# A change to a kernel

A Trainium2 kernel in raw Bass. Each change is traced through the code before it is run; then its result is given, and at the end why.

## The inputs

From the reference program:

~~~python
D_MODEL = 1024
BATCH = 1
SEQ = 512
DEPTH = 2
GRID_W = 64
CTX_LEN = 256
N_MIXERS = 2
N_ATTN_LAYERS = (DEPTH + N_MIXERS - 1) // N_MIXERS
N_RET_LAYERS = DEPTH // N_MIXERS
HEAD_DIM = 64
N_HEADS = D_MODEL // HEAD_DIM
N_KV_HEADS = N_HEADS // 4
GQA_GROUP = N_HEADS // N_KV_HEADS
WINDOW = 128
ATTN_BLOCK = 128
ATTN_PROJ = (N_HEADS + 2 * N_KV_HEADS) * HEAD_DIM
RET_HEADS = D_MODEL // 256
RET_QK_DIM = D_MODEL // RET_HEADS
RET_V_DIM = 2 * D_MODEL // RET_HEADS
RET_VWIDTH = 2 * D_MODEL
RET_CHUNK = 128
RET_PROJ = 2 * D_MODEL + 2 * RET_VWIDTH
D_FF = -(-8 * D_MODEL // (3 * 256)) * 256
ROPE_BASE = 10000.0
EPS = 1e-6
NEG_INF = -1e30
HY_WIDTH = D_MODEL // 4
HY_GROUPS = 4
ATT_WIDTH = D_MODEL // 2
ATT_HEADS = 4
ATT_HEAD_DIM = ATT_WIDTH // (2 * ATT_HEADS)
POOL_WINDOWS = (2, 4, 8, 16)
POOL_WIDTH = D_MODEL - HY_WIDTH - ATT_WIDTH
POOL_GROUP = POOL_WIDTH // len(POOL_WINDOWS)
IN_WIDTH = 3 * HY_WIDTH + 3 * ATT_WIDTH + POOL_WIDTH
ROPE_THETA = 500000.0
def setup_inputs(seed=0):
    out = dict(first_inputs(seed))
    for name, value in second_inputs(seed + 1).items():
        if name != "x":
            out[name + "_2"] = value
    return out
def setup_inputs(seed=0):
    import zlib
    import numpy as np
    out = dict(_drawn_inputs(seed))
    spreads = {}
    factors = {'norm1_g': 4.291,
     'norm2_g': 4.164,
     'attn_q_norm': 8.0,
     'attn_k_norm': 8.0,
     'attn_sink': 8.0,
     'ret_gn_g': 6.874,
     'hy_conv_b_2': 3.981,
     'hy_fb1_2': 5.807,
     'hy_freq1_2': 5.002,
     'hy_fb2_2': 4.341,
     'hy_freq2_2': 5.056,
     'att_lq1_2': 8.0,
     'att_lk1_2': 4.78,
     'att_lk2_2': 9.41,
     'att_subln_g_2': 3.531,
     'pool_b_2': 7.455,
     'pool_scale_2': 3.926,
     'moe_bgc_2': 5.582,
     'moe_bgf_2': 28.236,
     'ple_bg_2': 27.55,
     'att_lq2_2': 3.278}
    for name, (base, spread) in spreads.items():
        noise = np.random.default_rng([zlib.crc32(name.encode()), seed]).standard_normal(out[name].shape)
        drawn = base * np.exp(spread * noise) if base else spread * noise
        out[name] = jnp.asarray(drawn.astype(out[name].dtype))
    for name, factor in factors.items():
        out[name] = (out[name] * factor).astype(out[name].dtype)
    return out
~~~

## The kernel

This version passes the check below. Parts that the changes do not touch are left out, as marked.

~~~python
import math
from contextlib import ExitStack
import numpy as np
import concourse.bass as bass
from concourse import mybir
from concourse.alu_op_type import AluOpType as ALU
F32 = mybir.dt.float32
F32R = mybir.dt.float32r
ACT = mybir.ActivationFunctionType
AX = mybir.AxisListType
P = 128
D = 1024
S = 512
L = 256
# ... lines 15 to 26 left out
NB = 13056
# ... lines 28 to 36 left out
for _n, _w in (("cc", 16), ("ada_b", 96), ("n1", 16), ("n2", 16), ("qn", 1), ("kn", 1), ("sink", 16), ("dl", 8),
# ... lines 38 to 58 left out
    def then_inc(self, sem, by):
        return self
# ... lines 61 to 64 left out
    def wait_ge(self, sem, value):
        if self.met.get(sem.name, 0) < value:
            self.met[sem.name] = value
            if self.e is not None:
                self.e.wait_ge(sem, value)
    def matmul(self, o, w, x, first, last):
        return NOTHING if self.e is None else self.e.matmul(o, w, x, start=first, stop=last)
    def transpose(self, o, x, ident):
        return NOTHING if self.e is None else self.e.transpose(o, x, ident)
    def activation(self, *a, **k):
        return NOTHING if self.e is None else self.e.activation(*a, **k)
    def tensor_copy(self, *a):
        return NOTHING if self.e is None else self.e.tensor_copy(*a)
    def tensor_tensor(self, *a):
        return NOTHING if self.e is None else self.e.tensor_tensor(*a)
# ... lines 80 to 100 left out
        return 0 if self.e is None else self.e.value_load(x, min_val=low, max_val=high)
# ... lines 102 to 106 left out
    def done(self, *events, by=1):
        self.n += by
        for event in events:
            self.table[event] = self.n
        return self.sem, by
    def mark(self, event):
        self.table[event] = self.n
    def at(self, event):
        return self.sem, self.value(event)
    def value(self, event):
        return self.table[event] if self.sure else self.table.get(event, 0)
    def now(self):
        return self.sem, self.n
class Ring:
    def __init__(self, aps):
        self.aps, self.n, self.place, self.back, self.before = aps, 0, {}, {}, ()
# ... lines 123 to 128 left out
    def of(self, name):
        return self.aps[self.place.get(name, 0) % len(self.aps)]
# ... lines 131 to 133 left out
    def give(self, name, *counts):
        self.back[self.place.get(name, -1)] = counts
    def behind(self, name, q):
        return self.back.get(self.place[name] + 1 + q - len(self.aps), ())
def build(nc, io, out):
    ctx = ExitStack()
    with ctx:
# ... lines 141 to 152 left out
        BF = sb("BF", [P, NB])
# ... lines 154 to 157 left out
        IDT = sb("IDT", [P, P])
        MEAN = {n: sb(f"MEAN{n}", [P, P]) for n in (128, 512, 1024)}
        BD64 = sb("BD64", [P, P])
        SM = sb("SM", [P, 1100])
# ... lines 162 to 166 left out
        HD = nc.dram_tensor("placed_in", (NBLK * P, D), F32, kind="Internal").ap()
        OD = nc.dram_tensor("placed_out", (NBLK * P, D), F32, kind="Internal").ap()
# ... lines 169 to 181 left out
        XP = [(0, 0, S), (1, S, L)]
        XO = XP[:1]
        pe_done, act_done, dve_done, pool_done = (signal("s_" + n) for n in ("pe", "act", "dve", "pool"))
# ... lines 185 to 188 left out
        ada_in = [signal(f"l_a{z}") for z in range(12)]
        bank = ring([PS[:, i, :] for i in range(8)])
        small = [0]
        def sm(n):
# ... lines 193 to 195 left out
            return SM[:, a:a + n]
        def scr(i, n=512):
            return SCR[:, i, 0:n]
        def pc(name, a=0, n=1):
            c = PCOLS[name][0] + a
            return PRM[:, c:c + n]
        EPS6, EPS5, ONE = sm(1), sm(1), sm(1)
        class Weights:
            def __init__(self):
                n = len(UNITS)
                self.raw_aps = [RAW[:, i, :] for i in range(2)] + [BF[:, 6824 + 1024 * i:7848 + 1024 * i] for i in range(3)]
# ... lines 207 to 262 left out
        def hi_upto(act, event):
            while W.high < W.open["act"]:
# ... lines 265 to 274 left out
                act.activation(hi, W.raw_aps[W.raw[u]], ACT.Copy).then_inc(*act_done.done(("hi", u)))
# ... lines 276 to 305 left out
        def act_constants(act, name, place, at, event):
            src = io[name]
            act.dma_start(BF[:, at:at + src.shape[1]], src).then_inc(*const_in[place].done(event, by=16))
        def take_bank(pe, name, n=512):
            o = bank.take(name)[:, 0:n]
            for count in bank.empty(name):
                pe.wait_ge(*count)
            return o
        def pe_project(pe, key, kt, parts, x, ready=None):
            outs = [take_bank(pe, key + (j,), n) for j, _, n in parts]
# ... lines 316 to 331 left out
        def pe_outputs(pe, key, kt, parts, x, ready, order=None):
            order = order or range(kt)
            outs = [[take_bank(pe, key + (m, j), n) for j, _, n in parts] for m in range(2)]
# ... lines 335 to 361 left out
        def pe_tokens(pe, key, tl, us):
            j, c = (0, tl * P) if tl < 4 else (1, (tl - 4) * P)
            o = take_bank(pe, key)
# ... lines 365 to 386 left out
        def pe_mean(pe, s, j, n):
            o = take_bank(pe, ("mean", s, j), n)
# ... lines 389 to 402 left out
            dve.wait_ge(*dve_done.now())
        def dve_norm(dve, s, k, j, n, A, B, *counts):
            h = h_ring.take(("h", s, k, j))[:, 0:n]
            for count in (*h_ring.empty(("h", s, k, j)), *counts):
                dve.wait_ge(*count)
            r = sq_ring.of(("rr", s, j))[:, 0:n]
            dve.scalar_tensor_tensor(h, XS[j][:, k, :], A[:, k:k + 1], r, ALU.mult, ALU.mult).then_inc(
                *dve_done.done(("h", s, k, j)))
            if k == 7:
                sq_ring.give(("rr", s, j), dve_done.now())
        def dve_norm_lo(dve, s, k, j, n, B):
            if k % 2:
                return
            h = h_ring.of(("h", s, k, j))[:, 0:n]
            dve.wait_ge(*dve_done.at(("h", s, k, j)))
            dve.wait_ge(*act_done.at(("hi", s, k, j)))
            dve.scalar_tensor_tensor(HS[j].lo[:, k, :], h, B[:, k:k + 1], HS[j].hf[:, k, :], ALU.add, ALU.subtract).then_inc(
                *dve_done.done(("lo", s, k, j)))
            h_ring.give(("h", s, k, j), dve_done.now())
        def act_norm(act, s, k, j, n, B):
            h = h_ring.of(("h", s, k, j))[:, 0:n]
            act.wait_ge(*dve_done.at(("h", s, k, j)))
            act.activation(HS[j].hi[:, k, :], h, ACT.Identity, bias=B[:, k:k + 1]).then_inc(*act_done.done(("hi", s, k, j)))
            if k % 2:
                act.wait_ge(*act_done.now())
                act.activation(h, h, ACT.Identity, bias=B[:, k:k + 1]).then_inc(*act_done.done(("hb", s, k, j)))
        def pool_norm(pool, s, k, j, n):
            if k % 2 == 0:
                return
            h = h_ring.of(("h", s, k, j))[:, 0:n]
            pool.wait_ge(*act_done.at(("hb", s, k, j)))
            pool.tensor_tensor(HS[j].lo[:, k, :], h, HS[j].hf[:, k, :], ALU.subtract).then_inc(
                *pool_done.done(("lo", s, k, j)))
            h_ring.give(("h", s, k, j), pool_done.now())
        def free_h(eng, s):
            eng.wait_ge(*pe_done.at(("h used", s)))
        def rms_pe(pe, s, parts):
            for j, _, n in parts:
                pe_mean(pe, s, j, n)
        def rms_act(act, s, parts, B, before):
            for j, _, n in parts:
                act_root(act, s, j, n, EPS6)
            free_h(act, before)
            for j, _, n in parts:
                for k in range(8):
                    act_norm(act, s, k, j, n, B[:, 8 * j:8 * j + 8])
        def rms_dve(dve, s, parts, A, B, before):
            for j, _, n in parts:
                dve_root(dve, s, j, n)
            free_h(dve, before)
            for j, _, n in parts:
                for k in range(8):
                    dve_norm(dve, s, k, j, n, A[:, 8 * j:8 * j + 8], B[:, 8 * j:8 * j + 8])
                    dve_norm_lo(dve, s, k, j, n, B[:, 8 * j:8 * j + 8])
        def rms_pool(pool, s, parts, before):
            free_h(pool, before)
            for j, _, n in parts:
                for k in range(8):
                    pool_norm(pool, s, k, j, n)
        def dve_residual(dve, s, m, parts, gate, before):
            for j, _, n in parts:
                dve.wait_ge(*pe_done.at((s, "out", m, j)))
                if before is not None:
                    dve.wait_ge(*dve_done.at(("x", before, j, m)))
                x = XS[j][:, m, :]
                dve.scalar_tensor_tensor(x, bank.of((s, "out", m, j))[:, 0:n], gate(j, m), x, ALU.mult, ALU.add).then_inc(
                    *dve_done.done(("x", s, j, m)))
                bank.give((s, "out", m, j), dve_done.now())
        RING = [BF[:, i * 1024:i * 1024 + 1024] for i in range(12)]
# ... lines 472 to 477 stand in the diff
        def sp_ada(sp):
            load_unit(sp, 0)
            load_unit(sp, 1)
            for m in range(48):
                if m >= 12:
                    sp.wait_ge(*pe_done.at(("ada", m - 12)))
                sp.dma_start(RING[m % 12], io["ada0"][m]).then_inc(*ada_in[m % 12].done(("ada", m), by=16))
                if m in (16, 20, 24):
                    load_unit(sp, 2 + (m - 16) // 4)
        def sp_ada1(sp, m):
            sp.wait_ge(*(dve_done.at(("ada1", m - 6)) if m >= 6 else dve_done.at("attention over")))
            sp.dma_start(RING1[m % 6], io["ada1"][m]).then_inc(*ada_in[m % 6].done(("ada1", m), by=16))
        def pe_ada(pe):
# ... lines 491 to 508 stand in the diff
            act.dma_start(XF[:, :], io["xt"]).then_inc(*x_in.done("x", by=16))
            act.wait_ge(*prm_in.at("all"))
            act.wait_ge(*dve_done.at("constants"))
            act.activation(cact, pc("cc", 0, 16), ACT.Silu).then_inc(*act_done.done("cact"))
            act.activation(IDR[:, :], IDT[:, :], ACT.Copy).then_inc(*act_done.done("idr"))
            for k in range(8):
# ... lines 515 to 529 stand in the diff
            A, B = AB[i][q // 3]
            dve.scalar_tensor_tensor(A[:, 8 * j:8 * j + 8], mods[i][:, j, 8 * (q + 1):8 * (q + 2)], 1.0,
                                     pc("n2" if q else "n1", 8 * i, 8), ALU.add, ALU.mult).then_inc(*dve_done.done())
            dve.tensor_copy(B[:, 8 * j:8 * j + 8], mods[i][:, j, 8 * q:8 * q + 8]).then_inc(*dve_done.done(("AB", i, q)))
        def dve_ada(dve):
            dve.memset(EPS6, 1e-6).then_inc(*dve_done.done())
            dve.memset(EPS5, 1e-5).then_inc(*dve_done.done())
            dve.memset(ONE, 1.0).then_inc(*dve_done.done())
            for n in MEAN:
                dve.memset(MEAN[n][:, :], 1.0 / n).then_inc(*dve_done.done())
            dve.memset(BD64[:, :], 0.0).then_inc(*dve_done.done())
            dve.wait_ge(*dve_done.now())
            dve.memset(BD64[0:64, 0:64], 1.0 / 64).then_inc(*dve_done.done())
            dve.memset(BD64[64:128, 64:128], 1.0 / 64).then_inc(*dve_done.done("constants"))
            dve.wait_ge(*prm_in.at("all"))
            for k in range(8):
# ... lines 546 to 559 stand in the diff
            dve.wait_ge(*dve_done.now())
# ... lines 561 to 571 stand in the diff
            dve_scales(dve, 0, 3, 1)
        def dve_ada1(dve, m):
            dve.wait_ge(*const_in["c_f"].at("crow"))
            dve.wait_ge(*act_done.at("crow"))
            dve.wait_ge(*ada_in[m % 6].at(("ada1", m)))
            for j in range(2 if m < 16 else 1):
                if m:
                    dve.wait_ge(*dve_done.at(("ada1", m - 1, min(j, 1 if m < 17 else 0))))
                dve.tensor_tensor_reduce(DUMP[j], RING1[m % 6], CROW[:, j, :], 1.0, 0.0, ALU.mult, ALU.add,
                                         mods[1][:, j, m:m + 1]).then_inc(*dve_done.done(("ada1", m), ("ada1", m, j)))
            if m == 47:
                dve.wait_ge(*dve_done.now())
                for j, n in ((0, 48), (1, 16)):
                    dve.tensor_tensor(mods[1][:, j, 0:n], mods[1][:, j, 0:n], pc("ada_b", 48, n), ALU.add).then_inc(
                        *dve_done.done())
                dve.wait_ge(*dve_done.now())
                dve_scales(dve, 1, 0, 0)
                dve_scales(dve, 1, 0, 1)
                dve_scales(dve, 1, 3, 0)
        def pool_ada(pool):
            lo_upto(pool, "pool", "start")
            for j, _, n in XP:
                for k in range(8):
                    pool_norm(pool, "att", k, j, n)
        COS, SIN = BF[:, 0:512], BF[:, 512:1024]
        MSK = BF[:, 1024:1280].rearrange("p (a b) -> p a b", a=2)
        kD = BF[:, 1280:4352].rearrange("p (a t) -> p a t", a=4)
        vD = BF[:, 4352:5888].rearrange("p (a g d) -> p a g d", a=6, g=4)
        qT = [BF[:, 5888 + 1536 * i:7424 + 1536 * i].rearrange("p (a t) -> p a t", a=2) for i in range(2)]
        PR = ring([BF[:, 8960 + 640 * i:9600 + 640 * i] for i in range(6)])
        OP = [Pair(12288, 4, S), Pair(16384, 4, L)]
        nsink = sm(16)
        mx, nm, ss, es, rs = sm(8), sm(8), sm(8), sm(8), sm(8)
        def hn(i, role, j):
            a = 2304 * (i % 2) + 768 * ("sq", "q1", "rr").index(role)
            flat = SCR[:, :, :].rearrange("p a b -> p (a b)")
            return flat[:, a:a + S] if j == 0 else flat[:, a + S:a + T_ALL]
        HEADS = [("k", m) for m in range(2)] + [("q", 2 * g + m) for g in range(4) for m in range(2)]
        def head_dst(key, j):
            what, m = key
            if what == "k":
                return hn(m, "q1", j)
            c0, n = ((0, S), (S, L))[j]
            return qT[m // 2 % 2][:, m % 2, c0:c0 + n]
        def pe_head(pe, key):
            pe_project(pe, key, 8, XP, h_pair, h_ready("att"))
        def pe_head_mean(pe, key):
            i = HEADS.index(key)
            for j, _, n in XP:
                o = take_bank(pe, ("hm", key, j), n)
                pe.wait_ge(*act_done.at(("hsq", key, j)))
                pe.matmul(o, BD64[:, :], hn(i, "sq", j), True, True).then_inc(*pe_done.done(("hm", key, j)))
        def act_head(act, key):
            i = HEADS.index(key)
            for j, _, n in XP:
                hi_upto(act, key + (j,))
                act.wait_ge(*pe_done.at(key + (j,)))
                if i >= 2:
                    act.wait_ge(*(pool_done if j == 0 else dve_done).at(("head", HEADS[i - 2], j)))
                act.activation(hn(i, "sq", j), bank.of(key + (j,))[:, 0:n], ACT.Square).then_inc(
                    *act_done.done(("hsq", key, j)))
        def act_head_root(act, key):
            i = HEADS.index(key)
            for j, _, n in XP:
                act.wait_ge(*pe_done.at(("hm", key, j)))
                act.activation(hn(i, "rr", j), bank.of(("hm", key, j))[:, 0:n], ACT.Sqrt, bias=EPS6).then_inc(
                    *act_done.done(("hrr", key, j)))
                bank.give(("hm", key, j), act_done.now())
        def act_keys(act, m):
            for j, c0, n in XP:
                act.wait_ge(*(pool_done if j == 0 else dve_done).at(("head", ("k", m), j)))
                for g in range(2):
                    for h2 in range(2):
                        act.activation(kD[64 * h2:64 * h2 + 64, 2 * m + g, c0:c0 + n],
                                       hn(m, "q1", j)[64 * g:64 * g + 64, :], ACT.Copy).then_inc(*act_done.done())
            act_done.mark(("keys", m))
        def dve_head(dve, key):
            i = HEADS.index(key)
            for j, _, n in XP:
# ... lines 651 to 656 left out
                dve.tensor_scalar(hn(i, "q1", j), bank.of(key + (j,))[:, 0:n], pc("kn" if key[0] == "k" else "qn"), None,
                                  ALU.mult).then_inc(*dve_done.done(("hq1", key, j)))
                bank.give(key + (j,), dve_done.now())
        def dve_head_root(dve, key):
            i = HEADS.index(key)
            for j, _, n in XP:
# ... lines 663 to 714 left out
        def pe_values(pe, g, blk):
# ... lines 716 to 727 left out
            for jt in range(len(keys)):
# ... lines 729 to 733 left out
                for hh in range(4):
                    pe.wait_ge(*pool_done.at(("p", g, 4 * blk + hh)))
                    t = pe.transpose(tb[:, hh * P:(hh + 1) * P], PR.of(("p", g, 4 * blk + hh))[:, jt * P:(jt + 1) * P],
                                     IDT[:, :])
# ... lines 738 to 774 left out
        def pe_att_out(pe, g):
            a = 2 * (g % 2)
            for m in range(8):
                pe_project(pe, ("att", "out", g, m), 2, XP, lambda k, j: OP[j].pair(a + k),
                           lambda k, j: [pool_done.at(("o", g, b)) for b in (range(4) if j == 0 else (4, 5))])
            pe_done.mark(("o used", g))
        def act_att(act):
# ... lines 782 to 784 left out
            for tl in range(6):
                hi_upto(act, ("vt", tl))
                act.wait_ge(*pe_done.at(("vt", tl)))
                act.activation(vD[:, tl, :, :], bank.of(("vt", tl))[:, 0:256].rearrange("p (g d) -> p g d", g=4),
                               ACT.Copy).then_inc(*act_done.done(("v", tl)))
# ... lines 790 to 809 left out
        def act_exp(act, g, it):
# ... lines 811 to 819 left out
            act.activation(es[:, c:c + 1], pc("sink", h), ACT.Exp, bias=nm[:, c:c + 1]).then_inc(
                *act_done.done(("es", g, it)))
        def act_values(act, g, blk):
            n = 2 + span(blk)[2] // P
            for jt in range(1, n, 2):
# ... lines 825 to 828 left out
                act.activation(o, PS[:, 4, :], ACT.Copy).then_inc(*act_done.done(("pT", g, blk, jt)))
# ... lines 830 to 835 left out
            act.activation(sv[64:128], av[:, :, 1, :], ACT.Copy).then_inc(*act_done.done())
            act.activation(sv[0:64], av[:, :, 0, :], ACT.Copy).then_inc(*act_done.done(("acc", g, blk)))
# ... lines 838 to 841 left out
            act.activation(o.hi[:, a:a + 2, c:c + P], sv, ACT.Copy).then_inc(*act_done.done(("ohi", g, blk)))
        def act_att_out(act, g):
            for m in range(8):
                hi_upto(act, ("att", "out", g, m, 1))
                if g == 3:
                    for j, _, n in XP:
                        act_square(act, "ff0", m, j, n, XS[j][:, m, :], dve_done.at(("x", "att", 3, j, m)))
        def dve_att(dve):
            dve.tensor_scalar(nsink, pc("sink", 0, 16), -1.0, None, ALU.mult).then_inc(*dve_done.done())
# ... lines 851 to 907 left out
        def dve_att_out(dve, g):
            for m in range(8):
                for j, _, n in XP:
# ... lines 911 to 915 left out
                    dve.scalar_tensor_tensor(x, bank.of(key)[:, 0:n], mods[0][:, j, 16 + m:17 + m], x, ALU.mult, ALU.add
# ... lines 917 to 920 left out
            if g == 3:
                for j, _, n in XP:
# ... lines 923 to 958 left out
        ZERO = BF[:, 12544:13056]
# ... lines 960 to 973 left out
        def act_ff(act, s, i, parts, before, following, square):
            rms_act(act, s, parts, AB[i][1][1], before)
            for c, nf in enumerate(CHUNKS):
                for f in range(nf):
# ... lines 978 to 988 left out
                    for j, _, n in parts:
# ... lines 990 to 993 left out
                        act.activation(A_PAIR[j].hi[:, f, :], act_ring.of((s, c, f, j))[:, 0:n], ACT.Copy).then_inc(
# ... lines 995 to 1006 left out
        def dve_ff(dve, s, i, parts, before, before_x, following, square):
            rms_dve(dve, s, parts, AB[i][1][0], AB[i][1][1], before)
            for c, nf in enumerate(CHUNKS):
# ... lines 1010 to 1020 left out
                for m in range(8):
                    for j, _, n in parts:
# ... lines 1023 to 1026 left out
                        dve.scalar_tensor_tensor(x, bank.of(key)[:, 0:n], mods[i][:, j, 40 + m:41 + m], x, ALU.mult, ALU.add
# ... lines 1028 to 1058 left out
        RC = BF[:, 0:1024].rearrange("p (a t) -> p a t", a=2)
        RS = BF[:, 1024:2048].rearrange("p (a t) -> p a t", a=2)
        DIF = BF[:, 2048:2944]
        qR = BF[:, 2944:3968].rearrange("p (a t) -> p a t", a=2)
        kR = BF[:, 3968:5504].rearrange("p (a t) -> p a t", a=2)
        vR = BF[:, 5504:8576].rearrange("p (a t) -> p a t", a=6)
        ST = BF[:, 8576:11648].rearrange("p (a t) -> p a t", a=6)
        M1 = BF[:, 11648:12544]
# ... lines 1067 to 1076 left out
        def pe_ret(pe):
            rms_pe(pe, "ret", XP)
            for h in range(4):
                for isk, m in ret_qk():
                    parts = XP if isk else XO
# ... lines 1082 to 1088 left out
                for j in range(6):
                    o = take_bank(pe, ("rs", h, j))
# ... lines 1091 to 1095 left out
                for e in range(4):
                    o = take_bank(pe, ("ro", h, e))
# ... lines 1098 to 1104 left out
                o = take_bank(pe, ("rmean", h))
# ... lines 1106 to 1110 left out
                o = take_bank(pe, ("rvar", h))
# ... lines 1112 to 1121 left out
        def act_ret(act):
            rms_act(act, "ret", XP, AB[1][0][1], "ff0")
            act.wait_ge(*dve_done.at("e1"))
            act.activation(e2, e1, ACT.Exp).then_inc(*act_done.done("e2"))
            for h in range(4):
# ... lines 1127 to 1134 left out
                for isk, m in ret_qk():
                    hi_upto(act, ("rqk", h, isk, m, 0))
                    if isk:
# ... lines 1138 to 1140 left out
                        act.activation(kR[:, m, S:T_ALL], bank.of(("rqk", h, 1, m, 1))[:, 0:L], ACT.Copy).then_inc(
                            *act_done.done(("rqk", h, 1, m, 1)))
                        bank.give(("rqk", h, 1, m, 1), act_done.now())
                for half in range(2):
                    for tl in range(6):
# ... lines 1146 to 1149 left out
                        act.activation(vR[:, tl, half * 256:half * 256 + 256], bank.of(("rv", h, half, tl))[:, 0:256],
                                       ACT.Copy).then_inc(*act_done.done(("rv", h, half, tl)))
                        bank.give(("rv", h, half, tl), act_done.now())
                hi_upto(act, ("rv", h, 1, 5))
                for e in range(4):
# ... lines 1155 to 1157 left out
                    act.activation(OS[e], bank.of(("ro", h, e)), ACT.Copy).then_inc(*act_done.done(("ro", h, e)))
# ... lines 1159 to 1179 left out
                for e in range(4):
# ... lines 1181 to 1183 left out
                    act.activation(YP.hi[:, e, :], OS[e], ACT.Copy).then_inc(*act_done.done(("ry", h, e)))
# ... lines 1185 to 1188 left out
        def dve_ret(dve):
            rms_dve(dve, "ret", XP, AB[1][0][0], AB[1][0][1], "ff0")
            dl = pc("dl", 0, 8)
# ... lines 1192 to 1221 left out
            for h in range(4):
# ... lines 1223 to 1256 left out
                for e in range(4):
                    dve.wait_ge(*act_done.at(("rsq", h, e)))
                    dve.scalar_tensor_tensor(OS[e], OS[e], pc("gn", 4 * h + e), RR, ALU.mult, ALU.mult).then_inc(
# ... lines 1260 to 1264 left out
                for m in range(8):
# ... lines 1266 to 1269 left out
                    dve.scalar_tensor_tensor(x, bank.of(key), mods[1][:, 0, 16 + m:17 + m], x, ALU.mult, ALU.add).then_inc(
# ... lines 1271 to 1275 left out
        def pool_ret(pool):
            rms_pool(pool, "ret", XP, "ff0")
            for h in range(4):
                pool.wait_ge(*act_done.at(("M1", h)))
                pool.tensor_tensor(M1[:, 384:512], M1[:, 384:512], IDT[:, :], ALU.add).then_inc(*pool_done.done())
# ... lines 1281 to 1305 left out
        def pe_layer_norm(pe, s):
            o = take_bank(pe, ("mu", s))
# ... lines 1308 to 1310 left out
        def pe_variance(pe, s):
            o = take_bank(pe, ("mean", s, 0))
# ... lines 1313 to 1339 left out
        def ln_parts(name, i):
            a = 8 * i if name != "ln0" else 0
            return pc(name + "g", a, 8), pc(name + "b", a, 8)
        def h_stage(i):
            return "ln0" if i == 0 else ("ln2", 0)
        COS2, SIN2 = BF[:, 0:512], BF[:, 512:1024]
        ICN = BF[:, 1024:2048].rearrange("p (a t) -> p a t", a=2)
        ALT = BF[:, 2048:2049]
        pw, lq, wg = BF[:, 2056:2312], BF[:, 2312:2568], BF[:, 2568:2728]
        VK = BF[:, 2728:6824].rearrange("p (a b c) -> p a b c", a=4, b=2)
        q2 = BF[:, 6824:8872].rearrange("p (a t) -> p a t", a=4)
        k2 = BF[:, 8872:10920].rearrange("p (a t) -> p a t", a=4)
        vv = BF[:, 10920:12968].rearrange("p (a t) -> p a t", a=4)
        WIN = BF[:, 6824:8872].rearrange("p (a t) -> p a t", a=4)
        ZT = BF[0:33, 8872:9384]
        fws = BF[0:33, 9384:9448], BF[0:64, 9448:9512]
        fw3 = BF[0:64, 9512:10024]
# ... lines 1357 to 1362 left out
        rn, la, subg = SM[:, 488:490], SM[:, 490:494], SM[:, 494:495]
        nlam = la[:, 3:4]
        mx2, nm2, ss2, rs2 = (SM[:, 496 + 4 * k:500 + 4 * k] for k in range(4))
        vn = SM[:, 512:1024]
# ... lines 1367 to 1396 left out
        def pe_mix(pe, i):
# ... lines 1398 to 1400 left out
            for m in range(6):
# ... lines 1402 to 1404 left out
                elif m < 5:
                    if m == 1:
                        take_bank(pe, ("fsum", i))
# ... lines 1408 to 1416 left out
            for c in range(2):
                for k in range(4):
                    o = take_bank(pe, ("vkT", i, c, k))
                    pe.wait_ge(*dve_done.at(("vT", i)))
                    pe.transpose(o[:, 0:P], vT[:, c, k * P:k * P + P], IDT[:, :]).then_inc(*pe_done.done(("vkT", i, c, k)))
            for c in range(2):
                pe_project(pe, ("pu", i, c), 8, XO, h_pair)
            for c in range(2):
                o = take_bank(pe, ("pw", i, c))
# ... lines 1426 to 1431 left out
        def pe_hidden(pe, i, z, x):
            o = take_bank(pe, ("fh", i, z))
# ... lines 1434 to 1436 left out
        def pe_filter(pe, i, k):
            o = take_bank(pe, ("fk", i, k))
# ... lines 1439 to 1452 left out
        def pe_transform(pe, i):
            pe.wait_ge(*act_done.at(("vk", i)))
            pe.wait_ge(*pool_done.at(("vk", i, 3)))
            o = take_bank(pe, ("alt", i))
# ... lines 1457 to 1459 left out
            for m in range(4):
                u = next_unit(pe)
                for cs in range(2):
                    o = take_bank(pe, ("ft", i, m, cs))
# ... lines 1464 to 1466 left out
            hb = [take_bank(pe, ("hb", i, c)) for c in range(2)]
# ... lines 1468 to 1503 left out
        def pe_values2(pe, i, h):
# ... lines 1505 to 1511 left out
            for j in range(4):
# ... lines 1513 to 1515 left out
                for q in range(4):
                    pe.wait_ge(*dve_done.at(("mix", i, 4 * h + q)))
                    t = pe.transpose(tb[:, q * P:q * P + P], AR[(4 * h + q) % 8][:, j * P:j * P + P], IDT[:, :])
# ... lines 1519 to 1525 left out
        def act_put(act, i, k, x, *counts):
            for count in counts:
                act.wait_ge(*count)
            act.activation(Y2.hi[:, k, :], x, ACT.Copy).then_inc(*act_done.done(("y", i, k)))
        def act_mix(act, i):
            act.wait_ge(*const_in["c_a"].at(("c_2", i)))
            act.activation(WG[:, 0, :], wg, ACT.Copy).then_inc(*act_done.done(("wg", i)))
            act.wait_ge(*zero_out.at("all"))
            act_hidden(act, i, 0)
            for m in range(6):
                hi_upto(act, ("u", i, m, 0))
                act.wait_ge(*pe_done.at(("u", i, m, 0)))
                act.activation(uh[:, m, 1:513], bank.of(("u", i, m, 0)), ACT.Copy).then_inc(*act_done.done(("u", i, m)))
# ... lines 1539 to 1546 left out
            for half in range(2):
                for tl in range(4):
# ... lines 1549 to 1551 left out
                    act.activation(vv[:, tl, half * 256:half * 256 + 256], bank.of(key)[:, 0:256], ACT.Copy).then_inc(
# ... lines 1553 to 1555 left out
            for c in range(2):
                for k in range(4):
                    o = bank.of(("vkT", i, c, k))[:, 0:P]
                    act.wait_ge(*pe_done.at(("vkT", i, c, k)))
                    act.activation(VK[:, k, 0, c * P:c * P + P], o, ACT.Copy).then_inc(*act_done.done())
                    act.activation(VK[:, k, 1, c * P:c * P + P], o, ACT.Copy).then_inc(*act_done.done(("vk", i)))
# ... lines 1562 to 1567 left out
            act.activation(vn[0:1, :], bank.of(("alt", i))[0:1, :], ACT.Copy).then_inc(*act_done.done(("vn", i)))
            bank.give(("alt", i), act_done.now())
            for m in range(4):
                for cs in range(2):
                    act.wait_ge(*dve_done.at(("ft", i, m - 2) if m >= 2 else ("pm", i, 1)))
                    act.wait_ge(*pe_done.at(("ft", i, m, cs)))
                    act.activation(FTV[m % 2][:, 256 * cs:256 * cs + 256], bank.of(("ft", i, m, cs))[:, 0:256], ACT.Copy
# ... lines 1575 to 1609 left out
        def act_rot(act, i, m, x):
# ... lines 1611 to 1616 left out
            act.activation(rot_set(m)[0], x, ACT.Copy).then_inc(*act_done.done(("qk", i, m)))
# ... lines 1618 to 1620 left out
        def act_values2(act, i, h):
            for j in range(4):
                if j % 2:
# ... lines 1624 to 1626 left out
                    act.activation(AT2[1], PS[:, 1, :], ACT.Copy).then_inc(*act_done.done(("aT", i, h, j)))
# ... lines 1628 to 1631 left out
            act.activation(o, PS[:, 7, :], ACT.Copy).then_inc(*act_done.done(("oc", i, h)))
# ... lines 1633 to 1639 left out
        def dve_mix(dve, i):
# ... lines 1641 to 1666 left out
            for c in range(6):
                w = [pc("cw", 18 * i + 6 * k + c) for k in range(3)]
                o = x0[:, c, :] if c < 2 else CONV
                dve.wait_ge(*act_done.at(("u", i, c)))
                dve.tensor_scalar(o, uh[:, c, 0:512], w[0], pc("cb", 6 * i + c), ALU.mult, ALU.add).then_inc(*dve_done.done())
# ... lines 1672 to 1705 left out
            for c in range(2):
# ... lines 1707 to 1711 left out
                dve.scalar_tensor_tensor(o, vT[:, c, :], pc("hb", 2 * i + c), o, ALU.mult, ALU.add).then_inc(*dve_done.done())
                own()
                dve.tensor_tensor(o, o, x0[:, c, :], ALU.mult).then_inc(*dve_done.done(("y", i, c)))
            for z in range(2):
                dve.tensor_tensor_reduce(SM[:, 1028:1092], lq[:, 128 * z:128 * z + 64], lq[:, 128 * z + 64:128 * z + 128],
# ... lines 1717 to 1722 left out
            dve.tensor_scalar(subg, pc("sub", i), 1.0 - lam, None, ALU.mult).then_inc(*dve_done.done())
# ... lines 1724 to 1726 left out
                    for m in qk_tiles(("before", it)):
# ... lines 1728 to 1735 left out
                    for m in qk_tiles(("after", it)):
# ... lines 1737 to 1775 left out
        def dve_hidden(dve, i, z):
            a, k = HID[z]
            fb, fr = pc(("fb1", "fb2")[z], i)[0:64, :], pc(("fr1", "fr2")[z], i)[0:64, :]
# ... lines 1779 to 1797 left out
        def dve_pooling(dve, i, c):
# ... lines 1799 to 1832 left out
            dve.tensor_scalar(y, bank.of(("pw", i, c)), pc("pb", 2 * i + c), pc("psc", 2 * i + c), ALU.add, ALU.mult).then_inc(
# ... lines 1834 to 1890 left out
        LTB = BF[:, 12072:12072 + 128 + 15 * NBLK]
# ... lines 1892 to 1894 left out
        LGT = SM[:, 512:592].rearrange("p (a c) -> p a c", a=4)
        def region(a, n):
            return SM[:, a + 128:a + 128 + n]
# ... lines 1898 to 1901 left out
        M1s, M2s, CM, QQ = (SM[:, c:c + 64] for c in (832, 896, 960, 1024))
        NBL, TOT, ZZ = SM[:, 512:528], SM[:, 576:592], [SM[:, 528:552], SM[:, 552:576]]
        pos = SM[:, 512:520]
        sig_ring = ring([scr(0), scr(1), scr(2), scr(3)])
        TOK = BF[:, 2728:6824].rearrange("p (a f) -> p a f", a=4)
# ... lines 1907 to 1911 left out
        def act_embed(act, i, m):
# ... lines 1913 to 1918 left out
            act.activation(s, bank.of(key), ACT.Sigmoid, bias=pc("pleb", 8 * i + m)).then_inc(*act_done.done(("sg", i, m)))
# ... lines 1920 to 1933 left out
        def pe_route(pe, i):
            s = ("ln1", i)
            o = take_bank(pe, ("lg", i))
# ... lines 1937 to 1942 left out
            o = take_bank(pe, ("lgT", i))
            pe.wait_ge(*act_done.at(("lg", i)))
            for tl in range(4):
                t = pe.transpose(o[:, 20 * tl:20 * tl + 20], LGS[0:20, tl * P:tl * P + P], IDT[0:20, 0:20])
# ... lines 1947 to 1949 left out
            o = take_bank(pe, ("pl", i))
# ... lines 1951 to 1955 left out
            for tl in range(4):
                for z in range(2):
                    o = take_bank(pe, ("tk", i, tl, z))
# ... lines 1959 to 1970 left out
        def act_route(act, i):
            act.wait_ge(*pe_done.at(("lg", i)))
            act.activation(LGS[0:20, :], bank.of(("lg", i))[0:20, :], ACT.Copy).then_inc(*act_done.done(("lg", i)))
# ... lines 1974 to 1976 left out
            for z in range(2):
                act.wait_ge(*const_in[f"pt{z}"].at(("pt", i)))
                act.activation(PT.hi[:, z, :], PTS[z], ACT.Copy).then_inc(*act_done.done(("pt", i, z)))
# ... lines 1980 to 1998 left out
        def act_tokens(act, i, tl):
            act.wait_ge(*pe_done.at(("tk", i, tl, 1)))
            act.activation(TOK[:, tl, 512:1024], bank.of(("tk", i, tl, 1)), ACT.Copy).then_inc(*act_done.done(("tk", i, tl)))
            bank.give(("tk", i, tl, 1), act_done.now())
        def dve_route(dve, i):
# ... lines 2004 to 2027 left out
            for tl in range(4):
                tt(LGT[:, tl, :], lgp[:, tl, :], pc("mb", 20 * i, 20), ALU.add)
# ... lines 2030 to 2129 left out
        XB = [BF[:, 10024 + 1024 * z:11048 + 1024 * z] for z in range(2)]
# ... lines 2131 to 2134 left out
        def pe_turn_block(pe, i, n):
            for z in range(2):
                o = take_bank(pe, ("xt", i, n, z))
                pe.wait_ge(*xb_in[n % 2].at(("xb", i, n)))
                for q in range(4):
                    t = pe.transpose(o[:, q * P:q * P + P], XB[n % 2][:, (4 * z + q) * P:(4 * z + q + 1) * P], IDT[:, :])
                t.then_inc(*pe_done.done(("xt", i, n, z)))
        def pe_way_in(pe, i, n):
            o = take_bank(pe, ("wi", i, n))
# ... lines 2144 to 2150 left out
        def pe_way_out(pe, i, n):
            o = take_bank(pe, ("at", i, n))
            pe.wait_ge(*dve_done.at(("av", i, n)))
            for q in range(2):
                t = pe.transpose(o[:, q * P:q * P + P], HV[n % 2][:, q * P:q * P + P], IDT[:, :])
# ... lines 2156 to 2158 left out
            o = [take_bank(pe, ("eo", i, n, z)) for z in range(2)]
# ... lines 2160 to 2165 left out
        def pe_experts(pe, i):
# ... lines 2167 to 2172 left out
            mu = take_bank(pe, ("mu", s))
# ... lines 2174 to 2178 left out
            for tl in range(4):
                for z in range(2):
# ... lines 2181 to 2185 left out
                    for k in range(4):
                        t = pe.transpose(o[:, k * P:k * P + P], TOK[:, 2 * (tl % 2), (4 * z + k) * P:(4 * z + k + 1) * P],
                                         IDT[:, :])
# ... lines 2189 to 2201 left out
        def act_turn_block(act, i, n):
            for z in range(2):
# ... lines 2204 to 2206 left out
                act.activation(XTP[n % 2].hi[:, 4 * z:4 * z + 4, :], bank.of(("xt", i, n, z)).rearrange("p (k t) -> p k t", k=4),
                               ACT.Copy).then_inc(*act_done.done(("xt", i, n, z)))
# ... lines 2209 to 2222 left out
        def act_way_out(act, i, n):
# ... lines 2224 to 2226 left out
            act.activation(ATP[n % 2].hi[:, :, :], bank.of(("at", i, n))[:, 0:256].rearrange("p (k t) -> p k t", k=2), ACT.Copy
# ... lines 2228 to 2236 left out
            act.activation(OB[n % 2][:, 0:512], bank.of(("eo", i, n, 0)), ACT.Copy).then_inc(*act_done.done(("ob", i, n)))
# ... lines 2238 to 2241 left out
        def act_experts(act, i):
# ... lines 2243 to 2247 left out
            for tl in range(4):
                g = 2 * (tl % 2)
                act.wait_ge(*got_in[g].at(("g", i, tl)))
                act.activation(TOK[:, g, :], TOK[:, g, :], ACT.Copy, scale=w1[:, tl:tl + 1]).then_inc(
# ... lines 2252 to 2279 left out
            dve.tensor_tensor(a.lo[:, :, :], bank.of(("at", i, n))[:, 0:256].rearrange("p (k t) -> p k t", k=2), a.hf[:, :, :],
                              ALU.subtract).then_inc(*dve_done.done(("at", i, n)))
# ... lines 2282 to 2307 left out
        def pe_program(pe):
# ... lines 2309 to 2311 left out
            pe_ff(pe, "ff0", 0, XP, "ret")
# ... lines 2313 to 2320 left out
        def act_program(act):
# ... lines 2322 to 2326 left out
            act.activation(BF[:, 9088:11136], BF[:, 9088:11136], ACT.Silu).then_inc(*act_done.done("crow"))
            act_ff(act, "ff0", 0, XP, "att", "ret", True)
# ... lines 2329 to 2345 left out
        def dve_program(dve):
# ... lines 2347 to 2349 left out
            dve_ff(dve, "ff0", 0, XP, "att", "att", "ret", True)
# ... lines 2351 to 2364 left out
        def pool_program(pool):
            pool_ada(pool)
            pool_att(pool)
            pool_ff(pool, "ff0", 0, XP, "att")
# ... lines 2369 to 2384 left out
        for _ in range(2):
# ... lines 2386 to 2398 left out
def shape_constants():
# ... lines 2400 to 2433 left out
    win2 = np.concatenate([win, wb], 1).reshape(4, P, 512).transpose(1, 0, 2).reshape(P, 2048)
# ... lines 2435 to 2446 left out
    z[0:33] = np.concatenate([tl, np.cos(wpos * bands), -np.sin(wpos * bands)], 1).T
# ... lines 2448 to 2457 left out
    c["dft"] = np.stack(blocks).reshape(4, 8, P, P).transpose(0, 2, 1, 3).reshape(4, P, 1024).astype(f)
    IC, IS = C * (2 / 1024), Sn * (2 / 1024)
    IC[0] = 1 / 1024
    IS[0] = np.where(t % 2 == 0, 1, -1) / 1024
    c["idft"] = np.stack([IC, IS]).reshape(4, 2, P, S).transpose(0, 2, 1, 3).reshape(4, P, 1024).astype(f)
    lower = np.where(p[:, None] < p[None], 1.0 / P, 0.0)
    c["c_m"] = np.concatenate([lower, np.repeat(np.arange(NBLK), 15)[None] + np.zeros((P, 1))], 1).astype(f)
    return {k: np.ascontiguousarray(x) for k, x in c.items()}
def _units(blocks):
    return blocks.reshape(-1, UB, P, P).transpose(0, 2, 1, 3).reshape(-1, P, UB * P)
def _mk(w):
    k, m = w.shape
    return w.reshape(k // P, P, m // P, P).transpose(2, 0, 1, 3).reshape(-1, P, P)
def _out(w, order=None):
    b = _mk(w).reshape(8, -1, P, P)
    if order:
        b = b[:, list(order)]
    return np.concatenate([b[0, :-1], b[1, :-1], b[0, -1:], b[1, -1:], b[2:].reshape(-1, P, P)], 0)
def _km(w):
    k, m = w.shape
    return w.reshape(k // P, P, m // 256, 2, P).transpose(2, 0, 3, 1, 4).reshape(-1, P, P)
def _cols(v):
    return v.reshape(-1, P).T
def _rows(v):
    return np.broadcast_to(v.reshape(1, -1), (P, v.size))
def _top(v):
    o = np.zeros((P, v.shape[1]), v.dtype)
    o[:v.shape[0]] = v
    return o
def layouts(a):
    g = {}
    cat = np.concatenate
    g["xt"] = cat([a[n][0].T.reshape(8, P, -1).transpose(1, 0, 2).reshape(P, -1) for n in ("x", "ctx")], 1)
    cols = {
        "cc": np.stack([_cols(a["c"][0]), _cols(a["c_ctx"])], 2).reshape(P, 16),
        "ada_b": cat([_cols(a["ada_b"][i]) for i in range(2)], 1),
        "n1": _cols(a["norm1_g"]), "n2": _cols(a["norm2_g"]),
        "qn": np.tile(a["attn_q_norm"][0], 2)[:, None], "kn": np.tile(a["attn_k_norm"][0], 2)[:, None],
        "sink": _rows(a["attn_sink"][0]), "dl": _rows(a["ret_decay_logit"][0]),
        "gn": _cols(a["ret_gn_g"][0]),
        "ln0g": _cols(a["ln0_g_2"]), "ln0b": _cols(a["ln0_b_2"]),
        "ln1g": _cols(a["ln1_g_2"]), "ln1b": _cols(a["ln1_b_2"]),
        "ln2g": _cols(a["ln2_g_2"]), "ln2b": _cols(a["ln2_b_2"]),
        "cw": _cols(a["hy_conv_w_2"]), "cb": _cols(a["hy_conv_b_2"]), "hb": _cols(a["hy_bias_2"]),
        "fr1": _top(a["hy_freq1_2"].T), "fb1": _top(a["hy_fb1_2"].T),
        "fr2": _top(a["hy_freq2_2"].T), "fb2": _top(a["hy_fb2_2"].T),
        "sub": a["att_subln_g_2"].T,
        "pb": _cols(a["pool_b_2"]), "psc": _cols(a["pool_scale_2"]), "pleb": _cols(a["ple_bg_2"]),
        "mb": cat([_rows(a[n][i]) for i in range(2) for n in ("moe_bgc_2", "moe_bgf_2")], 1),
    }
    prm = np.zeros((P, NPRM), np.float32)
    for n, (at, w) in PCOLS.items():
        prm[:, at:at + w] = cols[n]
    g["prm"] = prm
    g["crow"] = _rows(cat([a["c"][0], a["c_ctx"]], 0))
    qkv = a["attn_w_qkv"][0]
    wo = a["attn_w_o"][0]
    g["att"] = _units(cat([_mk(qkv[:, 1024:1280]), _km(qkv[:, 1280:1536]), _mk(qkv[:, 0:256]),
                           *[b for g_ in range(4) for b in (
                               [_mk(qkv[:, 256 * g_ + 256:256 * g_ + 512])] if g_ < 3 else []) + [
                               _mk(wo[256 * g_:256 * g_ + 256])]]], 0))
    r, wo = a["ret_w_qkvg"][0], a["ret_w_o"][0]
    g["ret"] = _units(cat([b for h in range(4) for b in (
        _mk(r[:, 256 * h:256 * h + 256]), _mk(r[:, 1024 + 256 * h:1280 + 256 * h]),
        _km(r[:, 2048 + 512 * h:2560 + 512 * h]), _mk(r[:, 4096 + 512 * h:4608 + 512 * h]),
        _out(wo[512 * h:512 * h + 512]))], 0))
    wgs = [cat([a["moe_wgc_2"][i], a["moe_wgf_2"][i]], 1).reshape(8, P, 20) for i in range(2)]
    pws = np.zeros((2, 2, 2, 64, 2, 64), np.float32)
    for h in range(2):
        pws[:, :, h, :, h, :] = a["pool_w_2"].reshape(2, 2, 2, 64, 64)[:, :, h]
# ... lines 2528 to 2534 stand in the diff
            blocks += [_mk(w[:, 2 * P * f0:2 * P * (f0 + nf)]), _out(a["ffn_w_out"][i][P * f0:P * (f0 + nf)])]
            f0 += nf
        g[f"ff{i}"] = _units(cat(blocks, 0))
        w = a["w_in_2"][i]
        qk = [w[:, a_ + P * h:a_ + P * h + P] for h in range(4) for a_ in (768, 1280)]
        g[f"win{i}"] = _units(cat([_mk(w[:, 0:768]), *[_mk(z) for z in qk[0:2]], _km(w[:, 1792:2304]),
                                   _mk(w[:, 2304:2560])], 0))
        g[f"wqk{i}"] = _units(cat([_mk(z) for z in qk[2:]], 0))
        g[f"wout{i}"] = _units(_out(a["w_out_2"][i], OUT_ORDER))
        wg_, wp = _mk(a["ple_wg_2"][i]).reshape(8, 8, P, P), _mk(a["ple_wp_2"][i]).reshape(8, 2, P, P)
        g[f"ple{i}"] = _units(cat([wg_, wp], 1).reshape(-1, P, P))
        w = cat([a["moe_w1_2"][i], a["moe_w3_2"][i]], 2).reshape(16, 4, 2, P, 512).transpose(0, 1, 3, 2, 4)
        g[f"moe{i}"] = cat([w.reshape(16, 4, P, 1024), a["moe_w2_2"][i].reshape(16, 2, P, 1024)], 1).reshape(
            16 * EU, P, 1024)
        g[f"pt{i}"] = a["p_2"][i, 0].T.reshape(2, P, S).transpose(1, 0, 2)
        g[f"c_2{i}"] = cat([c2["c_2"], pws[i].reshape(2, P, P).transpose(1, 0, 2).reshape(P, 256),
                            *[_rows(a[n][i]) for n in ("att_lq1_2", "att_lk1_2", "att_lq2_2", "att_lk2_2")],
                            wgs[i].transpose(1, 0, 2).reshape(P, 160)], 1)
        g[f"c_f{i}"] = cat([c2["c_f"], _top(a["hy_fw1_2"][i]), _top(a["hy_fw2_2"][i]), _top(a["hy_fw3_2"][i])], 1)
    g.update({k: v for k, v in c2.items() if k not in ("c_2", "c_f")})
    return {k: np.ascontiguousarray(v) for k, v in g.items()}
def kernel(**inputs):
    import numpy as _np
    import concourse.bacc as _bacc
    from concourse.bass_utils import run_bass_kernel_spmd as _run
    a = {k: _np.asarray(v) for k, v in inputs.items()}
    nc = _bacc.Bacc("TRN2", target_bir_lowering=False, num_devices=1)
    arrays, io = {}, {}
    for name, v in layouts(a).items():
        arrays[f"in_{name}"] = v
        io[name] = nc.dram_tensor(f"in_{name}", v.shape, mybir.dt.from_np(v.dtype), kind="ExternalInput").ap()
    out = nc.dram_tensor("out_0", (P, 8, S), F32, kind="ExternalOutput").ap()
    build(nc, io, out)
    r = _run(nc, [arrays], core_ids=[0])
    got = r.results[0]["out_0"]
    return got.transpose(2, 1, 0).reshape(1, S, D)
~~~

## The check

Each version is built for the chip and then run in the instruction-level simulator with its race detector on. The run must end, and the outputs must be finite and agree with the reference within bounds. A version can fail by a data race, a semaphore race, a deadlock, NaN or inf, wrong values, a read of memory that it has not written, or a refusal by the build. The simulator fills memory that was never written with NaN and refuses most reads of bytes that still belong to an earlier tile.

## Change 1, to the kernel above

~~~diff
--- before.py
+++ after.py
@@ -472,6 +472,7 @@
         RING1 = [BF[:, 2944 + i * 1024:3968 + i * 1024] for i in range(6)]
         CROW = BF[:, 9088:11136].rearrange("p (j k) -> p j k", j=2)
         DUMP = SCR[:, 4:6, :].rearrange("p a b -> p (a b)"), SCR[:, 6:8, :].rearrange("p a b -> p (a b)")
+        ADA = [BF[:, 12288:12800], SM[:, 512:1024]]
         cact = sm(16)
         mods = [sm(96).rearrange("p (j m) -> p j m", j=2) for _ in range(2)]
         AB = [[(sm(16), sm(16)) for _ in range(2)] for _ in range(2)]
@@ -491,18 +492,27 @@
             pe.wait_ge(*prm_in.at("all"))
             pe.wait_ge(*dve_done.at("constants"))
             pe.wait_ge(*act_done.at("cact"))
-            for c in range(6):
+            for c in range(12):
                 o = take_bank(pe, ("ada", c))
-                for q in range(8):
-                    m = 8 * c + q
-                    pe.wait_ge(*ada_in[m % 12].at(("ada", m)))
-                    for k in range(8):
-                        t = pe.matmul(o[:, 2 * q:2 * q + 2], RING[m % 12][:, k * P:k * P + P], cact[:, 2 * k:2 * k + 2],
-                                      k == 0, k == 7)
-                    t.then_inc(*pe_done.done(("ada", m)))
-                if c == 1:
+                for q in range(4):
+                    r = 4 * c + q
+                    pe.wait_ge(*ada_in[r % 12].at(("ada", r)))
+                    u = RING[r % 12].rearrange("p (k c) -> p k c", k=2)
+                    pe.matmul(o[0:2, :], cact[:, 4 * q:4 * q + 2], u[:, 0, :], q == 0, False)
+                    pe.matmul(o[0:2, :], cact[:, 4 * q + 2:4 * q + 4], u[:, 1, :], False, q == 3).then_inc(
+                        *pe_done.done(("ada", r)))
+                if c:
+                    pe_ada_turn(pe, c - 1)
+                if c == 4:
                     rms_pe(pe, "att", XP)
                     pe_done.mark(("h used", "start"))
+            pe_ada_turn(pe, 11)
+        def pe_ada_turn(pe, c):
+            o = take_bank(pe, ("adaT", c))
+            pe.wait_ge(*act_done.at(("ada", c)))
+            for q in range(4):
+                t = pe.transpose(o[:, 2 * q:2 * q + 2], ADA[c % 2][0:2, q * P:q * P + P], IDT[0:2, 0:2])
+            t.then_inc(*pe_done.done(("adaT", c)))
         def act_start(act):
             act.dma_start(PRM[:, :], io["prm"]).then_inc(*prm_in.done(by=16))
             act.dma_start(IDT[:, :], io["ident"]).then_inc(*prm_in.done("all", by=16))
@@ -515,15 +525,25 @@
                 for j, _, n in XP:
                     act_square(act, "att", k, j, n, XS[j][:, k, :], x_in.at("x"))
             hi_upto(act, "start")
+        def act_ada_row(act, c):
+            act.wait_ge(*pe_done.at(("ada", 4 * c + 3)))
+            if c >= 2:
+                act.wait_ge(*pe_done.at(("adaT", c - 2)))
+            act.activation(ADA[c % 2][0:2, :], bank.of(("ada", c))[0:2, :], ACT.Copy).then_inc(*act_done.done(("ada", c)))
+            bank.give(("ada", c), act_done.now())
         def act_ada(act):
             act_start(act)
+            for c in range(5):
+                act_ada_row(act, c)
             for j, _, n in XP:
                 act_root(act, "att", j, n, EPS6)
             B = AB[0][0][1]
             act.wait_ge(*dve_done.at(("AB", 0, 0)))
-            for j, _, n in XP:
-                for k in range(8):
+            todo = [(k, j, n) for j, _, n in XP for k in range(8)]
+            for c in range(5, 12):
+                for k, j, n in todo[3 * (c - 5):3 * (c - 4)]:
                     act_norm(act, "att", k, j, n, B[:, 8 * j:8 * j + 8])
+                act_ada_row(act, c)
             act.wait_ge(*pe_done.at(("ada", 37)))
             act_constants(act, "c_l0", "c_a", 0, "c_l0")
         def dve_scales(dve, i, q, j):
@@ -546,14 +566,14 @@
                 for j, _, n in XP:
                     dve_add(dve, "att", k, j, n)
             def turned(c):
-                dve.wait_ge(*pe_done.at(("ada", 8 * c + 7)))
+                dve.wait_ge(*pe_done.at(("adaT", c)))
                 for j in range(2):
-                    v = bank.of(("ada", c))[:, 0:16].rearrange("p (m j) -> p j m", j=2)[:, j, :]
-                    dve.tensor_tensor(mods[0][:, j, 8 * c:8 * c + 8], v, pc("ada_b", 8 * c, 8), ALU.add).then_inc(
+                    v = bank.of(("adaT", c))[:, 0:8].rearrange("p (m j) -> p j m", j=2)[:, j, :]
+                    dve.tensor_tensor(mods[0][:, j, 4 * c:4 * c + 4], v, pc("ada_b", 4 * c, 4), ALU.add).then_inc(
                         *dve_done.done())
-                bank.give(("ada", c), dve_done.now())
-            turned(0)
-            turned(1)
+                bank.give(("adaT", c), dve_done.now())
+            for c in range(4):
+                turned(c)
             dve.wait_ge(*dve_done.now())
             dve_scales(dve, 0, 0, 0)
             dve_scales(dve, 0, 0, 1)
@@ -561,11 +581,11 @@
             A, B = AB[0][0]
             for j, _, n in XP:
                 dve_root(dve, "att", j, n)
-            for j, _, n in XP:
-                for k in range(8):
+            todo = [(k, j, n) for j, _, n in XP for k in range(8)]
+            for c in range(4, 12):
+                for k, j, n in todo[3 * max(c - 5, 0):3 * max(c - 4, 0)]:
                     dve_norm(dve, "att", k, j, n, A[:, 8 * j:8 * j + 8], B[:, 8 * j:8 * j + 8])
                     dve_norm_lo(dve, "att", k, j, n, B[:, 8 * j:8 * j + 8])
-            for c in range(2, 6):
                 turned(c)
             dve.wait_ge(*dve_done.now())
             dve_scales(dve, 0, 3, 0)
@@ -2528,7 +2548,7 @@
     c2 = shape_constants()
     for i in range(2):
         w = a["ada_w"][i]
-        g[f"ada{i}"] = w.T.reshape(48, P, D) if i else w.reshape(8, P, 48, P).transpose(2, 1, 0, 3).reshape(48, P, D)
+        g[f"ada{i}"] = w.T.reshape(48, P, D) if i else w.reshape(4, 2, P, 12, 512).transpose(3, 0, 2, 1, 4).reshape(48, P, D)
         w = a["ffn_w_in"][i].reshape(D, 2, NF, P).transpose(0, 2, 1, 3).reshape(D, 2 * DFF)
         f0, blocks = 0, []
         for nf in CHUNKS:
~~~

### Trace

1. The diff in order.
 - `ADA`: two row buffers, BF 12288:12800 and SM 512:1024.
 - `pe_ada`: 12 chunks of 4 units replace 6 chunks of 8. The output is `o[0:2, :]` of a bank, and `rms_pe` moves from c == 1 to c == 4.
 - `pe_ada_turn`: four transposes into a bank named ("adaT", c).
 - `act_ada_row`: PSUM row to ADA. Five calls come before the roots and seven are interleaved with the norms.
 - `turned`: reads ("adaT", c), 4 columns of mods at a time.
 - DVE loop: norms in threes between the `turned` calls.
 - `layouts`: ada0 gets a new order.

2. Does the data order match the product? `w.reshape(4, 2, P, 12, 512)` splits the input index as (q, kk, p) and the output index as (c, col). `transpose(3, 0, 2, 1, 4)` gives (c, q, p, kk, col), so unit r = 4c+q holds [P, 2, 512]. `u[:, 0, :]` is input block k = 2q, and its stationary operand `cact[:, 4 * q:4 * q + 2]` is columns 2k and 2k+1. `u[:, 1, :]` is k = 2q+1 with columns 4q+2 and 4q+3. The "cc" table stacks c and c_ctx on the last axis, so column 2k+j is stream j. At c = 11, q = 3, r is 47. The values agree.

3. Is the accumulation group sound? `q == 0` starts only the first of eight matmuls, and the second of each pair has False. The bank holds one group of [2, 512] fp32, exactly 2 KiB. Moving width 512 and stationary width 2 are legal. The Trainium skill's PSUM page says the start flag clears bits over the bank. No other group is open in that bank, so nothing is lost.

4. Transposes: the input is ADA [2, 128], the identity is IDT [2, 2], and the output `o[:, 2 * q:2 * q + 2]` is [128, 2]. Column 2q+j holds stream j of output block 4c+q. `turned` views `[:, 0:8]` as "p (m j) -> p j m" and writes `mods[0][:, j, 4 * c:4 * c + 4]` with `pc("ada_b", 4 * c, 4)`. Twelve calls cover 48 columns. Each of the four transposes writes its own columns and the last one carries the increment. The tensor engine page says matmuls complete in program order, so that increment covers all four. PE waited for `prm_in.at("all")`, so IDT is loaded.

5. Are the first scales early? `dve_scales(dve, 0, 0, j)` needs mods columns 0:16, and `for c in range(4): turned(c)` fills 0:16 before `dve.wait_ge(*dve_done.now())`. That closes.

6. Hazards on ADA. Row c waits `pe_done.at(("ada", 4 * c + 3))`, and from c = 2 it waits ("adaT", c-2) before it overwrites ADA[c%2]. Transpose c waits `act_done.at(("ada", c))`. Write to read and read to write are both ordered.

7. Who else owns those bytes? RING ends at 12288, so BF 12288:12800 lies beyond it. `PR` slot 5 is 12160:12800, written in attention from scores that PE issues after `pe_ada_turn(pe, 11)`. ZERO, 12544:13056, overlaps PR too, and its writer is not printed; its use belongs after attention. In SM, `rn` at 488 up to `vn` at 512 are later-stage names and the fixed columns suggest that `sm()` stays below 488; the allocator's total is not printed. EPS6, cact and mods come from `sm`, so they lie lower.

8. Banks. The takes run ada0, ada1, T0, ada2, T1, ada3, T2, ada4, T3, mean0, mean1, ada5, T4, and so on to T11, 26 in all. Take 8 (T3) reuses ada0's bank, given by row 0. Take 10 (mean1) reuses T0's, given by `turned(0)`. Take 16 (T6) reuses T3's, take 17 (ada8) mean0's, take 24 (T10) T6's, and take 25 (T11) ada8's. Each give comes from work that depends only on earlier PE work.

9. Deadlock in the interleave? `todo` has 16 items. ACT at c = 5 takes 0:3 and at c = 10 takes 15:18, the last one; c = 11 is empty. DVE's slices are the same for each c from 5, and c = 4 is empty. DVE `turned(4)` needs T4, in PE c = 5, which needs row 4, and ACT does that before the roots. PE's means at c = 4 need squares and adds that precede the rows. At c = 5 ACT norms 0..2 need DVE's h 0..2, which follow `turned(4)`; then row 5 lets T5 go, and `turned(5)` frees norms 3..5. At c = 11 DVE and ACT have no norms left. No cycle among these three.

10. Is there a cycle through SP? PE now stops at `pe_ada_turn(pe, 0)` after unit 7 until `act_start` ends, and that ends with `hi_upto(act, "start")`. SP passes m = 16 (waiting for unit 4) and issues `load_unit(sp, 2)`, but m = 20 waits ("ada", 8), which PE reaches only after turn 0. If "start" reached weight unit 3 or 4, ACT would wait for a load behind PE, and PE for ACT. The extent of "start" is in lines left out. The printed slots help: the BF raw slots at 6824 to 9896 overlap RING slots 6 to 9, live until the end, so early loads have only the two RAW slots. Five early loads with two slots mean that at least three are converted, and three converted plus two waiting is the natural fill. On that reading "start" ends at unit 2, which is loaded at m = 16. The printed lines show no cycle, but they do not exclude one.

11. Ring phase: the early takes grow from 8 to 26, so later names shift by two banks. Attention reads `PS[:, 4, :]` directly. How those banks are reserved is left out, so no finding can rest on it.

12. The tail: `pe_done.at(("ada", 37))` before `act_constants` still frees RING slots 0 and 1, last used by r = 36 and 37. The c_l0 region of COS, SIN and MSK is 1280 wide and fits in them. The refill wait `("ada", m - 12)` still matches the unit that used the slot, because r % 12 is unchanged.

13. Weighing: arithmetic, banks, ADA order and the three-engine interleave all close. The riskiest new access is ACT's overwrite of ADA[c%2], closed by `act.wait_ge(*pe_done.at(("adaT", c - 2)))`. Residual risk is a hang through `hi_upto(act, "start")`, then the shifted bank phase. The forecast is a pass.

Verdict before the run: it passes the check (chance of passing: 72 in 100).

### Result

The version passed the check. It also gave the right result on a Trainium2 chip.

## Why change 1 passed

A near version failed with a data race:

~~~text
RaceCondition: Single-core race (core 0)
WRITE(BF) without proper synchronization with prior op WRITE(BF) that updates l_a8 to 32, but this WRITE only waited on l_a8 >= 16. The prior op is SDMA packets on HWDGE queue of SP (qSPDynamicHW) engines 0,1,2,3,4,5,6,7,8,9,10,11,12,13,14,15 (#23 on engine 0).
Prior Instruction I-85 :  SP DMACopy wait:S[s_pe]>=10 out=[dt.float32@BF_set+8192:[[13056, 128], [1, 1024]]] in=[dt.float32@in_ada0_set+2621440:[[1024, 128], [1, 1024]]] queue=qSPDynamicHW mode=Copy oob_is_err=True cce_op=AluOpType.bypass single_packet=False ant_dge_precooked=True  update:S[l_a8]+=16
[cut]
~~~

From that version to this one:

~~~diff
--- before.py
+++ after.py
@@ -473,5 +473,5 @@
         CROW = BF[:, 9088:11136].rearrange("p (j k) -> p j k", j=2)
         DUMP = SCR[:, 4:6, :].rearrange("p a b -> p (a b)"), SCR[:, 6:8, :].rearrange("p a b -> p (a b)")
-        ADA = [CROW[:, 0, 0:512], SM[:, 512:1024]]
+        ADA = [BF[:, 12288:12800], SM[:, 512:1024]]
         cact = sm(16)
         mods = [sm(96).rearrange("p (j m) -> p j m", j=2) for _ in range(2)]
@@ -584,5 +584,5 @@
             todo = [(k, j, n) for j, _, n in XP for k in range(8)]
             for c in range(4, 12):
-                for k, j, n in todo[2 * (c - 4):2 * (c - 3)]:
+                for k, j, n in todo[3 * max(c - 5, 0):3 * max(c - 4, 0)]:
                     dve_norm(dve, "att", k, j, n, A[:, 8 * j:8 * j + 8], B[:, 8 * j:8 * j + 8])
                     dve_norm_lo(dve, "att", k, j, n, B[:, 8 * j:8 * j + 8])
~~~

The easiest place to break is ADA's bytes while the weight DMAs stream. `RING` fills BF 0:12288 and is refilled up to unit 47. `ADA = [BF[:, 12288:12800], SM[:, 512:1024]]` begins where `RING` ends.

The near version used `CROW[:, 0, 0:512]`, which is BF 9088:9600, across slots 8 (8192:9216) and 9. The message names the refill of slot 8: input offset 2621440 is unit 20, issued at s_pe>=10, after unit 8. The unnamed second write is likely row 2's Copy into ADA[0]. Through PE it knows only unit 8 (l_a8 >= 16), while unit 20 takes l_a8 to 32. The deciding rule, from the message, is that a write over bytes that an earlier DMA writes needs that DMA's completion; the DMA skill page says landing needs the full increment.

The second difference matters too (not run). With two norms per trip, DVE has issued norms 0 to 7 before `turned(7)`, but ACT needs norm 8 before row 7, which T7 needs: a cycle. Now DVE's `todo[3 * max(c - 5, 0):3 * max(c - 4, 0)]` matches ACT's `todo[3 * (c - 5):3 * (c - 4)]`. ADA reuse is kept by `act.wait_ge(*pe_done.at(("adaT", c - 2)))`.

The trace in hindsight. Step 7 decided it: "RING ends at 12288, so BF 12288:12800 lies beyond it" is what the near version broke. Step 9 closed the second real risk by matching the two slices. Step 13 named the ADA overwrite behind ("adaT", c-2) as riskiest; the near run shows placement against the streaming refills mattered as well.

Step 10's fill of the early loads was a guess about left-out lines; step 11's bank phase and step 7's `sm()` total also rested on them. Step 12 took the c_l0 width from the views. The pass settles these for this version: no hang through `hi_upto(act, "start")` and no fault from the shifted phase.

To carry over. When a new scratch buffer is placed during a phase whose DMA ring is still being refilled, compare its byte range with every ring slot; when two engines interleave norms with a chunk handshake, check that the producer's slice reaches the consumer's before each wait.
